# A change to a kernel

A Trainium2 kernel in raw Bass. Each change is traced through the code before it is run; then its result is given, and at the end why.

## The inputs

From the reference program:

~~~python
D_MODEL = 1024
BATCH = 1
SEQ = 256
DEPTH = 1
GDN_HEADS = 8
GDN_DK = 128
GDN_DV = 128
GDN_CONV = 4
GDN_CHUNK = 64
NSA_HEADS = 8
NSA_GROUPS = 2
NSA_DH = 128
CMP_BLOCK = 32
CMP_STRIDE = 16
CMP_HIDDEN = 256
SEL_BLOCK = 64
SEL_TOPN = 16
WINDOW = 512
NSA_Q_BLOCK = 32
FORCE_BONUS = 1000.0
REL_BUCKETS = 32
REL_MAX_DIST = 1024
FFN_HIDDEN = ((8 * D_MODEL + 3 * 256 - 1) // (3 * 256)) * 256
NORM_EPS = 1e-6
GDN_QK_W = GDN_HEADS * GDN_DK
GDN_V_W = GDN_HEADS * GDN_DV
NSA_W = NSA_HEADS * NSA_DH
NSA_KV_W = NSA_GROUPS * NSA_DH
IN_SPLITS = (GDN_QK_W, GDN_QK_W, GDN_V_W, GDN_V_W, GDN_HEADS, GDN_HEADS,
             NSA_W, 6 * NSA_KV_W, 3 * NSA_HEADS, 2 * D_MODEL)
IN_WIDTH = sum(IN_SPLITS)
kernel_name = "hybrid_gdn_nsa_gated_merge_swiglu"
_drawn_inputs = setup_inputs
def setup_inputs(seed: int = 0) -> dict:
    key = jax.random.key(seed)
    ks = jax.random.split(key, 21)
    L = DEPTH
    f32 = jnp.float32
    def nrm(k, shape, scale):
        return jax.random.normal(k, shape, f32) * scale
    dt = jnp.exp(jax.random.uniform(ks[5], (L, GDN_HEADS), f32, math.log(1e-3), math.log(1e-1)))
    return {
        "x": nrm(ks[0], (BATCH, SEQ, D_MODEL), 1.0),
        "norm1_w": 1.0 + nrm(ks[1], (L, D_MODEL), 0.02),
        "w_in": nrm(ks[2], (L, D_MODEL, IN_WIDTH), D_MODEL ** -0.5),
        "conv_w": nrm(ks[3], (L, GDN_CONV, 2 * GDN_QK_W + GDN_V_W), GDN_CONV ** -0.5),
        "a_log": jnp.log(jax.random.uniform(ks[4], (L, GDN_HEADS), f32, 1.0, 16.0)),
        "dt_bias": dt + jnp.log(-jnp.expm1(-dt)),
        "gdn_norm_w": 1.0 + nrm(ks[6], (L, GDN_DV), 0.02),
        "cmp_pe": nrm(ks[7], (L, 2, CMP_BLOCK, NSA_DH), 0.02),
        "cmp_w1": nrm(ks[8], (L, 2, CMP_BLOCK * NSA_DH, CMP_HIDDEN), (CMP_BLOCK * NSA_DH) ** -0.5),
        "cmp_w2": nrm(ks[9], (L, 2, CMP_HIDDEN, NSA_DH), CMP_HIDDEN ** -0.5),
        "q_norm_w": 1.0 + nrm(ks[10], (L, NSA_DH), 0.02),
        "k_norm_w": 1.0 + nrm(ks[11], (L, 3, NSA_DH), 0.02),
        "rel_bias": nrm(ks[12], (REL_BUCKETS, NSA_HEADS), 0.5),
        "w_proj_a": nrm(ks[13], (L, GDN_V_W, D_MODEL), GDN_V_W ** -0.5),
        "w_proj_b": nrm(ks[14], (L, NSA_W, D_MODEL), NSA_W ** -0.5),
        "w_out": nrm(ks[15], (L, D_MODEL, D_MODEL), D_MODEL ** -0.5),
        "norm2_w": 1.0 + nrm(ks[16], (L, D_MODEL), 0.02),
        "w_gate": nrm(ks[17], (L, D_MODEL, FFN_HIDDEN), D_MODEL ** -0.5),
        "w_up": nrm(ks[18], (L, D_MODEL, FFN_HIDDEN), D_MODEL ** -0.5),
        "w_down": nrm(ks[19], (L, FFN_HIDDEN, D_MODEL), FFN_HIDDEN ** -0.5),
    }
def setup_inputs(seed=0):
    import zlib
    import numpy as np
    out = dict(_drawn_inputs(seed))
    spreads = {}
    factors = {'norm1_w': 4.28,
     'gdn_norm_w': 8.0,
     'cmp_pe': 43.521,
     'q_norm_w': 8.0,
     'k_norm_w': 8.0,
     'norm2_w': 13.517,
     'rel_bias': 4.98}
    for name, (base, spread) in spreads.items():
        noise = np.random.default_rng([zlib.crc32(name.encode()), seed]).standard_normal(out[name].shape)
        drawn = base * np.exp(spread * noise) if base else spread * noise
        out[name] = jnp.asarray(drawn.astype(out[name].dtype))
    for name, factor in factors.items():
        out[name] = (out[name] * factor).astype(out[name].dtype)
    return out
~~~

## The kernel

This version passes the check below. Parts that the changes do not touch are left out, as marked.

~~~python
import math
from contextlib import ExitStack
import concourse.bass as bass
import numpy as np
from concourse import mybir
D_MODEL, SEQ = 1024, 256
HEADS, DH = 8, 128
GROUPS = 2
CMP_BLOCK, CMP_STRIDE, CMP_HIDDEN = 32, 16, 256
NCMP = SEQ // CMP_STRIDE - CMP_BLOCK // CMP_STRIDE + 1
CONV = 4
REL_BUCKETS, REL_MAX_DIST = 32, 1024
FFN = ((8 * D_MODEL + 3 * 256 - 1) // (3 * 256)) * 256
EPS = 1e-6
P = 128
TT = SEQ // P
KT = D_MODEL // P
CW = 256
# ... lines 19 to 28 left out
ROW_N1, ROW_N2, ROW_GDN, ROW_QN, ROW_KN, ROW_PE = 0, KT, 2 * KT, 2 * KT + 1, 2 * KT + 2, 2 * KT + 5
NROWS = ROW_PE + 2 * CMP_BLOCK
# ... lines 31 to 46 left out
CHUNKS = weight_chunks()
# ... lines 48 to 51 left out
UNSPLIT = ("cmpk", "cmpv")
# ... lines 53 to 56 left out
BANK_USE, COPY_NO, BANK_USER = {}, {}, []
# ... lines 58 to 66 left out
NRAW = 3
# ... lines 68 to 73 left out
SPLIT = [n for n, (k, _) in enumerate(CHUNKS) if k not in UNSPLIT]
# ... lines 75 to 84 left out
GRING = 3
# ... lines 86 to 133 left out
def hybrid_block(nc, x, norm1_w, w_in, conv_w, a_log, dt_bias, gdn_norm_w, cmp_pe, cmp_w1, cmp_w2,
# ... lines 135 to 139 left out
    with ctx:
# ... lines 141 to 152 left out
        NSPL = 2
        raw = [own(f"raw{i}", [P, KT, CW]) for i in range(NRAW)]
        w_hi = [own(f"w_hi{i}", [P, KT, CW], f32r) for i in range(NSPL)]
        w_lo = [own(f"w_lo{i}", [P, KT, CW], f32r) for i in range(NSPL)]
# ... lines 157 to 172 left out
        x_sb = ar(0, "x_sb", (P, TT, D_MODEL))
        xn_sb = ar(1, "xn_sb", (P, TT, D_MODEL))
# ... lines 175 to 223 left out
        ones = own("ones", [P, 4])
# ... lines 225 to 231 left out
        cols_b = own("cols_b", [P, NROWS])
# ... lines 233 to 244 left out
        warm = own("warm", [P, 1])
        scol = {n: own("s_" + n, [P, 8]) for n in ("c", "d", "x", "nm", "se", "fac")}
        xs = own("xs", [P, TT, 3])
        kcT = own("kcT", [P, GROUPS, 32])
        ps = [ctx.enter_context(nc.psum_tensor(f"ps{i}", [P, 512], f32)) for i in range(8)]
        stream_ps = ps[0:2]
        first_ps = [ps[0][:, 0:SEQ], ps[6][:, 0:SEQ]]
        gdn_ps, row_ps = ps[2:5], ps[2:6]
        log_ps, pt_ps, pv_ps = ps[5], ps[6], ps[7]
        def sem(name):
            return ctx.enter_context(nc.semaphore(name))
        raw_in = [sem(f"raw_in{i}") for i in range(NRAW + 1)]
# ... lines 257 to 264 stand in the diff
        x_tile = [sem(f"x_tile{t}") for t in range(TT)]
        n1_in, bias_mm, bias_set = sem("n1_in"), sem("bias_mm"), sem("bias_set")
        vec_in, ident_in, const_in, levels_in, small_in, misc_in = sem("vec_in"), sem("ident_in"), sem("const_in"), sem("levels_in"), sem("small_in"), sem("misc_in")
        bias_out, bias_in = sem("bias_out"), sem("bias_in")
        csum_mm, csum_out, csum_tr = sem("csum_mm"), sem("csum_out"), sem("csum_tr")
        xres_in, out_done = sem("xres_in"), sem("out_done")
# ... lines 271 to 277 stand in the diff
        g_mm = sem("g_mm")
        g_out = [sem(f"g_out{i}") for i in range(GRING)]
        et_ready, kf_ready, ss_ready, on_ready = (sem(n) for n in (
            "et_ready", "kf_ready", "ss_ready", "on_ready"))
        o_scaled = sem("o_scaled")
# ... lines 283 to 304 left out
        def wait_lo(eng, s):
            if s == 0:
                eng.wait_ge(first_lo, 2)
                eng.wait_ge(second_lo, 1)
            else:
                eng.wait_ge(lo_done, s)
        def wait_bank(eng, n, t=0):
            kind, i = CHUNKS[n]
# ... lines 313 to 319 left out
            m, part = BANK_USER[BANK_USE[n] + t - 2]
            kind, i = CHUNKS[m]
            if kind in COPIED:
                eng.wait_ge(copied, COPY_NO[m] + part + 1)
            elif kind in ("mga", "mgb"):
                eng.wait_ge(mg_done, i + part + 1 + (4 if kind == "mgb" else 0))
            else:
                eng.wait_ge({"gz": zs_done, "pa": pa_done, "pb": pb_read, "wo": x1_done}[kind], i + part + 1)
# ... lines 328 to 330 left out
        def chunk_source(n):
            kind, i = CHUNKS[n]
            wide = lambda w, c: w.rearrange("(k p) n -> p k n", p=P)[:, :, c:c + CW]
            first = {"gk": GK, "gq": GQ, "gv": GV, "gz": GZ, "nq": NQ, "kc": NKV, "vc": NKV + KV_W, "ks": NKV + 2 * KV_W,
                     "vs": NKV + 3 * KV_W, "kw": NKV + 4 * KV_W, "vw": NKV + 5 * KV_W, "mga": MGATE, "mgb": MGATE + D_MODEL}
            if is_wide(n):
                w, c0 = (w_in[0], first[kind]) if kind in first else ({"pa": w_proj_a, "pb": w_proj_b, "wo": w_out}[kind][0], 0)
                c0 += i // 2 * 2 * CW
                k0 = i % 2 * KT // 2
                return [(None, w.rearrange("(k p) n -> p k n", p=P)[:, k0:k0 + KT // 2, c0:c0 + 2 * CW])]
            if kind in first:
                return [(slice(0, CW), wide(w_in[0], first[kind] + i * CW))]
            if kind in ("pa", "pb", "wo"):
                return [(slice(0, CW), wide({"pa": w_proj_a, "pb": w_proj_b, "wo": w_out}[kind][0], i * CW))]
            if kind in ("cmpk", "cmpv"):
                w = cmp_w1[0, 0 if kind == "cmpk" else 1].rearrange("(j p) n -> p j n", p=P)
                return [(slice(0, CW), w[:, i * KT:(i + 1) * KT, :])]
            if kind == "gu":
                return [(slice(0, P), w_gate[0].rearrange("(k p) n -> p k n", p=P)[:, :, i * P:(i + 1) * P]),
                        (slice(P, CW), w_up[0].rearrange("(k p) n -> p k n", p=P)[:, :, i * P:(i + 1) * P])]
            return [(None, w_down[0].rearrange("(k p) n -> p k n", p=P)[:, 2 * i:2 * i + 2, :])]
# ... lines 352 to 354 left out
        def loads_before(n):
            return sum(len(chunk_source(m)) for m in range(n + 1) if RAW_OF[m] == RAW_OF[n])
# ... lines 357 to 359 left out
        def level_columns(name):
            return {f"X{LEVELS - 1}": slice(0, P // 2), f"Z{LEVELS - 1}": slice(P // 2, P)}.get(name, slice(0, P))
        def level_tiles(l):
            s = P // 2
            if l < LEVELS - 1:
                return [(slice(s * d, s * d + s),) * 2 for d in range(P // s)]
            return [(slice(0, P // 2), slice(P // 2, P))]
        def problems(t, b):
            return t[:, 4 * b:4 * b + 4, :]
        def window(c, r, g):
            dst = flat[:].rearrange("p j (g n) -> p j g n", g=GROUPS)[:, 16 * r:16 * r + 16, g, 0:NCMP]
            src = cmp_raw[:, c, g, :].rearrange("p (n j) -> p j n", j=CMP_STRIDE)[:, :, r:r + NCMP]
            e = cols_b[:, ROW_PE + c * CMP_BLOCK + r * 16:ROW_PE + c * CMP_BLOCK + (r + 1) * 16]
            return dst, src, e.unsqueeze(2).to_broadcast([P, 16, NCMP])
        def pcol(name, b):
            return col[name][:, 2 * b:2 * b + 2, :].rearrange("p h t -> p (h t)")
        def wide_col(name, b):
            return pcol(name, b).unsqueeze(2).to_broadcast([P, 4, P])
        block = ctx.enter_context(nc.Block())
        @block.sync
        def _(sp):
# ... lines 381 to 386 stand in the diff
                    sp.wait_ge(csum_mm, 2)
                if m is not None:
                    if m in SPLIT_NO:
                        sp.wait_ge(hi_done, SPLIT_NO[m] + 1)
                        wait_lo(sp, SPLIT_NO[m])
                    else:
                        sp.wait_ge(half_done, 2 * m + 2)
                for where, src in chunk_source(n):
# ... lines 395 to 411 stand in the diff
                sp.dma_start(out[0].rearrange("(t p) d -> p t d", p=P)[:, t, c], out_sb[:, t, c]).then_inc(out_done, 16)
            sp.wait_ge(out_done, 16 * len(OUT_PIECES))
        @block.gpsimd
        def _(pool):
            nc.gpsimd.memset(ones[:], 1.0).then_inc(ones_set, 1)
# ... lines 417 to 426 left out
            pool.wait_ge(hi_done, 1)
            nc.gpsimd.tensor_tensor(w_lo[0][:, KT // 2:, :], raw[0][:, KT // 2:, :], w_hi[0][:, KT // 2:, :].bitcast(f32),
                                    ALU.subtract).then_inc(second_lo, 1)
            for k in range(8):
# ... lines 431 to 433 left out
                src = (kT if k < 4 else qT)[:, 4 * (k % 4):4 * (k % 4) + 4, :]
                nc.gpsimd.tensor_tensor(csq[k % 4][:].rearrange("p a (t c) -> p (a t) c", t=TT), src, src, ALU.mult).then_inc(conv_sq, 1)
# ... lines 436 to 442 left out
            for r in range(2):
                for g in range(GROUPS):
                    dst, src, e = window(0, r, g)
                    nc.gpsimd.tensor_tensor(dst, src, e, ALU.add).then_inc(flat_done, 1)
# ... lines 447 to 463 left out
            pool.wait_ge(hi_done, SPLIT_NO[AHEAD[-1]] + 1)
# ... lines 465 to 494 left out
        def _(act):
            count = [0]
            def link(ins):
                count[0] += 1
                ins.then_inc(act_step, 1)
                act.wait_ge(act_step, count[0])
            act.dma_start(rows_b[ROW_N1:ROW_N1 + KT, :], norm1_w[0].rearrange("(k p) -> k p", p=P)).then_inc(n1_in, 16)
            act.dma_start(rows_a[:], conv_w[0].rearrange("j (c p) -> (j c) p", p=P)).then_inc(vec_in, 16)
            act.dma_start(rows_b[ROW_N2:ROW_N2 + KT, :], norm2_w[0].rearrange("(k p) -> k p", p=P)).then_inc(vec_in, 16)
            act.dma_start(rows_b[ROW_GDN:ROW_GDN + 1, :], gdn_norm_w).then_inc(vec_in, 16)
# ... lines 505 to 512 stand in the diff
                if s >= NSPL:
# ... lines 514 to 535 stand in the diff
                act.wait_ge(small_in, 32)
                nc.scalar.activation(wsm_hi[:], wsm[:], ACT.Copy).then_inc(pre_act, 1)
            def small_out():
                act.wait_ge(pre_pe, 4)
                nc.scalar.activation(small_ch[:], ps[7][0:NSMALL, 0:SEQ], ACT.Copy).then_inc(small_raw, 1)
            def small_gates():
                act.wait_ge(cols_ready, 1)
                link(nc.scalar.activation(col["t0"][:], col["t0"][:], ACT.Exp))
                act.wait_ge(misc_in, 80)
                nc.scalar.activation(par[:, 0, :], par[:, 0, :], ACT.Exp)
                nc.scalar.activation(col["t0"][:], col["t0"][:], ACT.Ln, bias=ones[:, 0:1]).then_inc(pre_act, 1)
            def decay_factors():
                act.wait_ge(cols_ready, 2)
                nc.scalar.activation(col["eg"][:], col["gc"][:], ACT.Exp)
                nc.scalar.activation(col["kf"][:], col["gl"][:], ACT.Exp)
                nc.scalar.activation(col["beta"][:], small[:, :, HEADS:2 * HEADS].rearrange("p t h -> p h t"), ACT.Tanh, scale=0.5)
                nc.scalar.activation(gates[:], small[:, :, 2 * HEADS:], ACT.Tanh, scale=0.5).then_inc(pre_act, 1)
            def decays():
                for b in range(NB):
                    wait_use(act, "row", b)
                    nc.scalar.activation(problems(ET, b), problems(ET, b), ACT.Exp, scale=-1.0).then_inc(et_ready, 1)
            def evacuate(n, steps="ab"):
                kind, i = CHUNKS[n]
                if kind == "gu" and "a" in steps:
                    for half, (part, copied_one) in enumerate(((gsum, gside), (usum, uside))):
                        act.wait_ge(half_done, 2 * n + 1 + half)
                        if i >= 2:
                            act.wait_ge(gu_done, i - 1)
                        nc.scalar.activation(part[i % 2][:], gu_banks(i)[half][:, SEQ:], ACT.Copy).then_inc(copied_one, 1)
                    if i == 0:
                        act.wait_ge(rows_mm, 1)
                        nc.scalar.activation(rstd_rows[:], ps[6][:, 0:SEQ], ACT.Copy).then_inc(rows_out, 1)
# ... lines 568 to 578 left out
                act.wait_ge(half_done, 2 * n + 2)
                if kind in ("gk", "gq", "gv"):
# ... lines 581 to 588 left out
                    for a in range(2):
                        part = first_ps[a] if n == 0 else bank[:, a, :]
# ... lines 591 to 606 left out
            def evacuate_wide(n, t):
                kind, i = CHUNKS[n]
                j = i - 1 + t
                if kind == "nq":
# ... lines 611 to 616 left out
                    for q in range(4):
                        h = 2 * (i - 1) + q
                        nc.scalar.activation(sc[0][:, q // 2, q % 2 * P:(q % 2 + 1) * P], bank[:, q * P:(q + 1) * P], ACT.Square,
                                             accum_out=col["rn"][:, h, t:t + 1]).then_inc(nq_sq, 1)
# ... lines 621 to 674 left out
            def gdn(name, blocks):
                if name == "row":
                    return
                for b in blocks:
                    u = stage_use(name, b)
                    bank, done = gdn_ps[u % GRING], g_out[u % GRING]
# ... lines 681 to 690 left out
                    elif name == "v1":
                        act.wait_ge(g_mm, u + 1)
                        link(nc.scalar.activation(problems(AXb, b)[:, 1:4:2, :], b4[:, 0:2, :], ACT.Copy))
                        for hh in range(2):
                            h = 2 * b + hh
                            ins = nc.scalar.activation(problems(Db, b)[:, 2 * hh + 1, :], b4[:, 2 + hh, :], ACT.Copy,
                                                       scale=col["gl"][:, h, 1:2])
# ... lines 698 to 704 left out
            def misc(m):
                if m in (TURN_KS, TURN_KW):
# ... lines 707 to 709 left out
                    nc.scalar.activation(dst, log_ps[:].rearrange("p (t g c) -> p t g c", t=TT, g=GROUPS), ACT.Copy,
                                         scale=wk[:, 1 + j:2 + j]).then_inc(m_out, 1)
                elif m == TURN_KC:
                    act.wait_ge(m_pe, m + 1)
                    act.wait_ge(ones_set, 3)
                    nc.scalar.activation(kcT[:, :, 0:NCMP], log_ps[:, 0:32].rearrange("p (g c) -> p g c", g=GROUPS)[:, :, 0:NCMP],
                                         ACT.Copy, scale=wk[:, 0:1]).then_inc(m_out, 1)
# ... lines 717 to 726 left out
                elif m == LOGITS_C:
                    act.wait_ge(m_pe, m + 1)
                    nc.scalar.activation(sc[0][:].rearrange("p a c -> p (a c)"), log_ps[:], ACT.Copy).then_inc(m_out, 1)
                elif m == TURN_PC:
                    act.wait_ge(m_pe, m + 1)
                    nc.scalar.activation(pcT[:], log_ps[:].rearrange("p (a c) -> p a c", a=2 * TT), ACT.Copy).then_inc(m_out, 1)
            def hidden(c):
                act.wait_ge(hid_mm, c + 1)
                nc.scalar.activation(hid[:, c, :, :].rearrange("p a m -> p (a m)"), ps[6][:, CW:CW + 64], ACT.Tanh, scale=0.5).then_inc(hid_th, 1)
            def unit(i):
                if i < len(UNITS):
# ... lines 738 to 740 left out
                    for a in range(2):
                        nc.scalar.activation(sc[i % 3][:, a, 0:w], sc[i % 3][:, a, 0:w], ACT.Exp,
                                             bias=scol["nm"][:, 2 * (i % 3) + a:2 * (i % 3) + a + 1],
                                             accum_out=scol["se"][:, 2 * (i % 3) + a:2 * (i % 3) + a + 1]).then_inc(e_done, 1)
                if 2 <= i < len(UNITS) + 2:
# ... lines 746 to 751 left out
                    nc.scalar.activation(pt[j % 2][:, 0:nb, :], pt_ps[:].rearrange("p (a c) -> p a c", a=4)[:, 0:nb, :], ACT.Copy).then_inc(t_out, 1)
                if i >= 3:
# ... lines 754 to 756 left out
                    nc.scalar.activation(nqT[:, h, t * P:(t + 1) * P], pv_ps[:, 0:P], ACT.Copy).then_inc(v_out, 1)
            def second_norm(i):
                act.wait_ge(tr_ready, 4 + i + 1)
                for k in (2 * i, 2 * i + 1):
                    nc.scalar.activation(h_hi[:, k, :], ps[2 + k // 2][:, (k % 2) * SEQ:(k % 2 + 1) * SEQ], ACT.Copy,
                                         scale=cols_b[:, ROW_N2 + k:ROW_N2 + k + 1]).then_inc(h_hi_done, 1)
# ... lines 763 to 771 stand in the diff
                        evacuate(n - 1, "a" if n in GU_OPENING else "ab")
                    if CHUNKS[n - 1] in LAST_OF_KIND:
                        evacuate_late(n - 1)
                    if n + 1 < len(CHUNKS) and n not in LATE_IN_SLOT:
                        for m in slot_splits(n):
# ... lines 777 to 781 left out
                    if CHUNKS[n - 1] not in LAST_OF_KIND:
# ... lines 783 to 797 left out
                if n in (6, 10):
                    act.wait_ge(csum_mm, 1 if n == 6 else 2)
                    nc.scalar.activation(csum[:], ps[5][:], ACT.Copy).then_inc(csum_out, 1)
                for half in range(2):
# ... lines 802 to 810 left out
                    if n - 1 in (AT["cmpk", 3], AT["cmpv", 3]) and half == 0:
                        act.wait_ge(half_done, 2 * n)
                        nc.scalar.activation(hid_tok[:], ps[6][:, 0:CW], ACT.Copy).then_inc(hid_raw, 1)
# ... lines 814 to 819 left out
                    if (n, half) == SOFTMAX_C:
                        act.wait_ge(pc_s, 1)
                        nc.scalar.activation(pc[:], pc[:], ACT.Exp).then_inc(pc_e, 1)
                    for b in SPLIT_YA.get((n, half), []):
                        u = stage_use("ot", b)
                        act.wait_ge(g_mm, u + 1)
                        nc.scalar.activation(ya_hi[:, 2 * b:2 * b + 2, :].rearrange("p k c -> p (k c)"), gdn_ps[u % GRING][:], ACT.Copy,
                                             scale=zw[:]).then_inc(ya_hi_done, 1)
# ... lines 828 to 834 left out
                if n == AT["mgb", 0]:
                    act.wait_ge(v_out, len(UNITS))
                    for b in range(NB):
                        nc.scalar.activation(yb_hi[:, 2 * b:2 * b + 2, :], nqT[:, 2 * b:2 * b + 2, :], ACT.Copy).then_inc(yb_hi_done, 1)
        @block.vector
        def _(dve):
            count = [0]
            def link(ins):
# ... lines 843 to 850 stand in the diff
                dve.wait_ge(hi_done, s + 1)
                nc.vector.tensor_tensor(w_lo[s % NSPL][:], raw[RAW_OF[n]][:], w_hi[s % NSPL][:].bitcast(f32),
                                        ALU.subtract).then_inc(lo_done, 1)
            def rsqrt(y, xx, u, done=None):
                link(nc.vector.tensor_scalar(u.bitcast(i32), xx.bitcast(i32), 1, None, ALU.logical_shift_right))
                link(nc.vector.tensor_scalar(y.bitcast(i32), u.bitcast(i32), -1, 0x5F1FFFF9, ALU.mult, ALU.add))
                link(nc.vector.tensor_tensor(u, y, y, ALU.mult))
                link(nc.vector.scalar_tensor_tensor(u, u, -1.0, xx, ALU.mult, ALU.mult))
                link(nc.vector.scalar_tensor_tensor(y, u, RSQ_B, y, ALU.add, ALU.mult))
                link(nc.vector.tensor_tensor(u, y, y, ALU.mult))
                link(nc.vector.scalar_tensor_tensor(u, u, RSQ_A ** 2, xx, ALU.mult, ALU.mult))
                link(nc.vector.scalar_tensor_tensor(u, u, -10.0 / 3.0, u, ALU.add, ALU.mult))
                last = nc.vector.scalar_tensor_tensor(y, u, 5.0, y, ALU.add, ALU.mult)
                if done is None:
                    link(last)
                else:
                    last.then_inc(done, 1)
            def radicand(dst, sums, scale, eps, after=1.0):
                return nc.vector.tensor_scalar(dst, sums, scale * RSQ_C / after ** 2, eps * RSQ_C / after ** 2, ALU.mult, ALU.add)
            def h_low(before, row, tiles=range(KT)):
                for k in tiles:
                    dve.wait_ge(h_hi_done, before + 2 * (k // 2) + 2)
                    nc.vector.scalar_tensor_tensor(h_lo[:, k, :], ps[2 + k // 2][:, (k % 2) * SEQ:(k % 2 + 1) * SEQ],
                                                   cols_b[:, row + k:row + k + 1], h_hi[:, k, :].bitcast(f32),
                                                   ALU.mult, ALU.subtract).then_inc(h_lo_done, 1)
# ... lines 876 to 910 stand in the diff
            def small_split():
                dve.wait_ge(pre_act, 1)
                nc.vector.tensor_tensor(wsm_lo[:], wsm[:], wsm_hi[:].bitcast(f32), ALU.subtract).then_inc(pre_dve, 1)
            def small_columns():
# ... lines 915 to 918 left out
                link(nc.vector.tensor_tensor(col["t1"][:], a, par[:, 1, :].unsqueeze(2).to_broadcast([P, HEADS, TT]), ALU.add))
# ... lines 920 to 922 left out
            def small_gates():
                dve.wait_ge(pre_act, 2)
                link(nc.vector.tensor_tensor(col["t1"][:], col["t1"][:], col["t0"][:], ALU.add))
                nc.vector.scalar_tensor_tensor(col["g"][:], col["t1"][:], -1.0, par[:, 0, :].unsqueeze(2).to_broadcast([P, HEADS, TT]), ALU.mult, ALU.mult).then_inc(pre_dve, 1)
            def decay_factors():
                dve.wait_ge(pre_pe, 5)
# ... lines 929 to 931 left out
                nc.vector.tensor_tensor(col["gl"][:].rearrange("p h t -> p (h t)"), ps[7][:, 400:416],
                                        col["gc"][:].rearrange("p h t -> p (h t)"), ALU.subtract).then_inc(cols_ready, 1)
            def stage_columns():
                dve.wait_ge(pre_act, 3)
                link(nc.vector.tensor_scalar(col["beta"][:], col["beta"][:], 0.5, 0.5, ALU.mult, ALU.add))
# ... lines 937 to 939 left out
                link(nc.vector.tensor_scalar(gates[:], gates[:], 0.5, 0.5, ALU.mult, ALU.add))
            def conv(k):
                dve.wait_ge(copied, k + 1)
                step = [0, 0]
                for j in range(CONV - 1):
                    for a in range(2):
                        acc, src = cacc[k % 2][:, a, :], cin[k % 2]
# ... lines 947 to 959 left out
            def gdn(name, blocks):
                for b in blocks:
                    u = stage_use(name, b)
                    bank, done = gdn_ps[u % GRING], g_out[u % GRING]
# ... lines 964 to 1047 left out
            def flatten():
                dve.wait_ge(copied, COPY_NO[AT["vc", 0]] + 1)
                dve.wait_ge(half_done, 2 * AT["cmpk", 3] + 2)
                for r in range(2):
                    for g in range(GROUPS):
                        dst, src, e = window(1, r, g)
# ... lines 1054 to 1059 left out
            def misc(m):
                if m == W2_K:
                    dve.wait_ge(m_pe, m + 1)
                    link(nc.vector.tensor_copy(kc[:].rearrange("p g d -> p (g d)"), log_ps[0:NCMP, 0:GROUPS * DH]))
                    for g in range(GROUPS):
                        link(nc.vector.tensor_tensor_reduce(sc[0][0:NCMP, 0, 0:DH], kc[:, g, :], kc[:, g, :], 1.0, 0.0, ALU.mult, ALU.add,
                                                            accum_out=scol["d"][0:NCMP, g:g + 1]))
# ... lines 1067 to 1187 left out
            for n in range(len(CHUNKS) + 1):
# ... lines 1189 to 1236 left out
                for half in range(2):
# ... lines 1238 to 1268 left out
                    for b in SPLIT_YA.get((n, half), []):
                        dve.wait_ge(ya_hi_done, b + 1)
                        nc.vector.scalar_tensor_tensor(ya_lo[:, 2 * b:2 * b + 2, :].rearrange("p k c -> p (k c)"), gdn_ps[stage_use("ot", b) % GRING][:], zw[:],
                                                       ya_hi[:, 2 * b:2 * b + 2, :].rearrange("p k c -> p (k c)").bitcast(f32),
                                                       ALU.mult, ALU.subtract).then_inc(ya_lo_done, 1)
# ... lines 1274 to 1283 left out
                if n == AT["mgb", 0]:
                    for b in range(NB):
                        dve.wait_ge(yb_hi_done, b + 1)
                        nc.vector.tensor_tensor(yb_lo[:, 2 * b:2 * b + 2, :], nqT[:, 2 * b:2 * b + 2, :], yb_hi[:, 2 * b:2 * b + 2, :].bitcast(f32), ALU.subtract).then_inc(yb_lo_done, 1)
            for i, (t, c) in enumerate(OUT_PIECES):
                if i < 3:
                    dve.wait_ge(dn_last, i + 1)
                else:
                    dve.wait_ge(half_done, 2 * len(CHUNKS))
                bank = ps[4 + 2 * t + c.start // 512][:, c.start % 512:(c.stop - 1) % 512 + 1]
                nc.vector.scalar_tensor_tensor(out_sb[:, t, c], bank, scol["x"][:, 4 + t:5 + t], x1[:, t, c], ALU.mult, ALU.add).then_inc(fin, 1)
        @block.tensor
        def _(pe):
            def three(pairs, bank, lhs, rhs, start, stop):
                (lh, ll), (rh, rl) = pairs
                pe.matmul(bank, lhs(lh), rhs(rh), start=start, stop=False)
                pe.matmul(bank, lhs(lh), rhs(rl), start=False, stop=False)
# ... lines 1301 to 1342 stand in the diff
                    pe.matmul(ps[7][:, 400 + t:416:2], ones_sq[:], col["g"][:, :, t], start=True, stop=True)
                for b in range(NB):
                    last = pe.matmul(ps[7][32 * b:32 * b + 4, 0:P], pcol("g", b), upper[:], start=True, stop=True)
                last.then_inc(pre_pe, 1)
            def half_chunk(n, half):
                kind, i = CHUNKS[n]
# ... lines 1349 to 1357 stand in the diff
                else:
                    pe.wait_ge(raw_in[RAW_OF[n]], 16 * loads_before(n))
                acts, split = (h_hi, h_lo), None
                if kind == "pa":
                    acts, split = (ya_hi, ya_lo), (ya_hi_done, ya_lo_done)
                if kind == "pb":
                    acts, split = (yb_hi, yb_lo), (yb_hi_done, yb_lo_done)
                if kind == "wo":
                    acts, split = (mix_hi, mix_lo), (mix_hi_done, mix_lo_done)
                if kind in ("cmpk", "cmpv"):
# ... lines 1368 to 1374 left out
                    for j in range(KT):
                        g = 32 * (j % 4)
                        last = pe.matmul(ps[6][g:g + 32, 0:CW], flat[:, i * KT + j, :], raw[RAW_OF[n]][:, j, :],
                                         start=(i == 0 and j < 4), stop=(i == 3 and j >= 4))
                        if j == KT // 2 - 1:
                            last.then_inc(half_done, 1)
# ... lines 1381 to 1393 left out
                elif kind == "gu":
# ... lines 1395 to 1409 left out
                    elif half == 0:
                        row_tiles(0, range(KT - 2))
                        pe.wait_ge(x1_done, 4)
                        to_channels(x1, (KT - 2, KT - 1), tr_ready)
# ... lines 1414 to 1417 left out
                elif is_wide(n):
# ... lines 1419 to 1422 left out
                    for j in range(KT // 2):
                        k = i % 2 * KT // 2 + j
                        if split and i < 2 and half == 0 and k % 2 == 0:
                            for parts in split:
                                pe.wait_ge(parts, k // 2 + 1)
                        last = three((acts, w4), bank, lambda a: a[:, k, half * P:(half + 1) * P], lambda a: a[:, j, :],
                                     k == 0, k == KT - 1)
                else:
                    bank = stream_ps[BANK_USE[n] % 2][:, half * SEQ:(half + 1) * SEQ]
                    if n == 0:
                        if half == 1:
                            return None
                        both = [(o, slice(a * P, (a + 1) * P)) for a, o in enumerate(first_ps)]
                        for k in range(KT):
                            if k < KT // 2:
                                pe.wait_ge(first_hi, k // 2 + 1)
                            else:
                                pe.wait_ge(hi_done, 1)
                            pe.wait_ge(h_hi_done, k + 1)
                            for o, c in both:
                                pe.matmul(o, hi[:, k, c], h_hi[:, k, :], start=(k == 0), stop=False)
                            if k < KT // 2:
                                pe.wait_ge(first_lo, k // 2 + 1)
                                for o, c in both:
                                    pe.matmul(o, lo[:, k, c], h_hi[:, k, :], start=False, stop=False)
# ... lines 1448 to 1454 stand in the diff
                            for k in range(KT // 2, KT):
# ... lines 1456 to 1469 stand in the diff
                        if kind in TOKEN_MAJOR:
                            last = three((acts, (hi, lo)), bank, lambda a: a[:, k, half * P:(half + 1) * P], lambda a: a[:, k, :],
                                         k == 0, k == KT - 1)
                        else:
                            last = three(((hi, lo), acts), bank, lambda a: a[:, k, half * P:(half + 1) * P], lambda a: a[:, k, :],
# ... lines 1475 to 1492 left out
            def decay_rows():
                pe.wait_ge(rows_cum, NB)
                pe.wait_ge(sel_done, 1)
                for q in range(4):
                    for b in range(NB):
                        group = slice(32 * b, 32 * b + 4)
# ... lines 1499 to 1502 left out
            def gdn(name, blocks):
# ... lines 1504 to 1506 left out
                for b in blocks:
# ... lines 1508 to 1520 left out
                    elif name == "knT" or name[0] == "T":
                        if name[0] == "T":
                            src, before = Db, f"Y{name[1:]}"
                        else:
                            src, before = AXb, "kt"
# ... lines 1526 to 1602 left out
            def misc(m):
# ... lines 1604 to 1633 left out
                elif m in (TURN_LC, TURN_PC):
                    for b in range(2 * TT):
                        src = sc[0][:].rearrange("p a c -> p (a c)")[:, b * P:(b + 1) * P] if m == TURN_LC else pc[:, b].rearrange("p c n -> p (c n)")
# ... lines 1637 to 1756 left out
~~~

## The check

Each version is built for the chip and then run in the instruction-level simulator with its race detector on. The run must end, and the outputs must be finite and agree with the reference within bounds. A version can fail by a data race, a semaphore race, a deadlock, NaN or inf, wrong values, a read of memory that it has not written, or a refusal by the build. The simulator fills memory that was never written with NaN and refuses most reads of bytes that still belong to an earlier tile.

## Change 1, to the kernel above

~~~diff
--- before.py
+++ after.py
@@ -257,8 +257,10 @@
         hi_done, lo_done = sem("hi_done"), sem("lo_done")
         first_hi, first_lo, second_lo = sem("first_hi"), sem("first_lo"), sem("second_lo")
         early_hi, early_lo, cols_set = sem("early_hi"), sem("early_lo"), sem("cols_set")
-        raw_first = sem("raw_first")
-        rstd_ready = sem("rstd_ready")
+        raw_first, raw_second = sem("raw_first"), sem("raw_second")
+        root_in, rstd_ready = sem("root_in"), sem("rstd_ready")
+        roots = sem("roots")
+        raw_early = [sem(f"raw_early{i}") for i in range(2)]
         rows_cum, sel_done, et_masked = sem("rows_cum"), sem("sel_done"), sem("et_masked")
         half_done = sem("half_done")
         copied = sem("copied")
@@ -271,7 +273,7 @@
         ones_set, relb_set, d_init = sem("ones_set"), sem("relb_set"), sem("d_init")
         dve_step, act_step = sem("dve_step"), sem("act_step")
         pre_pe, pre_dve, pre_act = sem("pre_pe"), sem("pre_dve"), sem("pre_act")
-        xss, xn_done, xn_late = sem("xss"), sem("xn_done"), sem("xn_late")
+        xss, xn_done, n1_cols = sem("xss"), sem("xn_done"), sem("n1_cols")
         tr_ready, h_hi_done, h_lo_done = sem("tr_ready"), sem("h_hi_done"), sem("h_lo_done")
         conv_acc, conv_done, conv_sq = (sem(n) for n in ("conv_acc", "conv_done", "conv_sq"))
         cols_ready, rk_ready, rq_ready, rn_ready = sem("cols_ready"), sem("rk_ready"), sem("rq_ready"), sem("rn_ready")
@@ -381,6 +383,9 @@
             for t in range(TT):
                 sp.dma_start(x_sb[:, t, :], x[0, t * P:(t + 1) * P, :]).then_inc(x_tile[t], 16)
             sp.dma_start(ident[:], c_ident).then_inc(ident_in, 16)
+            def load_halves(n):
+                for k, landed in ((slice(0, KT // 2), raw_early[n - 1]), (slice(KT // 2, KT), raw_in[n])):
+                    sp.dma_start(raw[n][:, k, :], chunk_source(n)[0][1][:, k, :]).then_inc(landed, 16)
             def load_chunk(n):
                 m = RAW_BEFORE[n]
                 if m is None and n in AHEAD:
@@ -395,17 +400,17 @@
                     r = raw[RAW_OF[n]]
                     dst = r[:, :, where] if where is not None else r[:].rearrange("p k c -> p (k c)").rearrange("p (k c) -> p k c", k=src.shape[1])
                     sp.dma_start(dst, src).then_inc(raw_in[RAW_OF[n]], 16)
-            for k, landed in ((slice(0, KT // 2), raw_first), (slice(KT // 2, KT), raw_in[0])):
+            for k, landed in ((slice(0, 2), raw_first), (slice(2, KT // 2), raw_second), (slice(KT // 2, KT), raw_in[0])):
                 sp.dma_start(raw[0][:, k, :], chunk_source(0)[0][1][:, k, :]).then_inc(landed, 16)
-            sp.wait_ge(n1_in, 16)
-            sp.wait_ge(vec_in, 96)
-            load_chunk(1)
+            sp.wait_ge(x_tile[1], 16)
+            load_halves(1)
+            load_halves(2)
             sp.dma_start(upper[:], c_upper).then_inc(const_in, 16)
-            load_chunk(2)
+            load_chunk(3)
             wi = w_in[0].rearrange("(k p) n -> p k n", p=P)
             sp.dma_start(wsm[:, :, 0:2 * HEADS], wi[:, :, GA:GA + 2 * HEADS]).then_inc(small_in, 16)
             sp.dma_start(wsm[:, :, 2 * HEADS:], wi[:, :, NGATE:NGATE + 3 * HEADS]).then_inc(small_in, 16)
-            for n in range(3, len(CHUNKS)):
+            for n in range(4, len(CHUNKS)):
                 load_chunk(n)
             for i, (t, c) in enumerate(OUT_PIECES):
                 sp.wait_ge(fin, i + 1)
@@ -505,8 +510,18 @@
             act.dma_start(rows_b[ROW_QN:ROW_QN + 1, :], q_norm_w).then_inc(vec_in, 16)
             act.dma_start(rows_b[ROW_KN:ROW_KN + 3, :], k_norm_w[0]).then_inc(vec_in, 16)
             act.dma_start(rows_b[ROW_PE:NROWS, :], cmp_pe[0].rearrange("c j d -> (c j) d")).then_inc(vec_in, 16)
+            def split_hi_halves(n):
+                act.wait_ge(raw_early[n - 1], 16)
+                if n >= NSPL:
+                    act.wait_ge(half_done, 2 * SPLIT[n - NSPL] + 2)
+                nc.scalar.activation(w_hi[n % NSPL][:, 0:KT // 2, :], raw[n][:, 0:KT // 2, :], ACT.Copy).then_inc(early_hi, 1)
+                act.wait_ge(raw_in[n], 16)
+                nc.scalar.activation(w_hi[n % NSPL][:, KT // 2:, :], raw[n][:, KT // 2:, :], ACT.Copy).then_inc(hi_done, 1)
             def split_hi(n):
                 if n not in SPLIT_NO:
+                    return
+                if n == 2:
+                    split_hi_halves(n)
                     return
                 s = SPLIT_NO[n]
                 act.wait_ge(raw_in[RAW_OF[n]], 16 * loads_before(n))
@@ -514,22 +529,27 @@
                     act.wait_ge(half_done, 2 * SPLIT[s - NSPL] + 2)
                 nc.scalar.activation(w_hi[s % NSPL][:], raw[RAW_OF[n]][:], ACT.Copy).then_inc(hi_done, 1)
             act.wait_ge(ones_set, 1)
-            nc.scalar.activation(warm[:], ones[:, 0:1], ACT.Exp)
+            nc.scalar.activation(warm[:], ones[:, 0:1], ACT.Sqrt)
+            act.wait_ge(root_in, 1)
+            nc.scalar.activation(scol["x"][:, 4:5], scol["x"][:, 0:1], ACT.Sqrt).then_inc(roots, 1)
             act.wait_ge(x_tile[1], 16)
-            nc.scalar.activation(xn_sb[:, 1, 512:], x_sb[:, 1, 512:], ACT.Square, accum_out=scol["c"][:, 2:3]).then_inc(xss, 1)
-            act.wait_ge(rstd_ready, 1)
-            nc.scalar.activation(xn_sb[:, 1, 0:512], x_sb[:, 1, 0:512], ACT.Copy, scale=scol["x"][:, 5:6]).then_inc(xn_done, 1)
+            nc.scalar.activation(xn_sb[:, 1, :], x_sb[:, 1, :], ACT.Square, accum_out=scol["c"][:, 2:3]).then_inc(xss, 1)
+            act.wait_ge(root_in, 2)
+            nc.scalar.activation(scol["x"][:, 5:6], scol["x"][:, 1:2], ACT.Sqrt).then_inc(roots, 1)
+            act.wait_ge(pre_pe, 1)
+            nc.scalar.activation(cols_b[:, ROW_N1:ROW_N1 + KT], ps[7][:, P + ROW_N1:P + ROW_N1 + KT], ACT.Copy).then_inc(n1_cols, 1)
             act.wait_ge(raw_first, 16)
             nc.scalar.activation(w_hi[0][:, 0:2, :], raw[0][:, 0:2, :], ACT.Copy).then_inc(first_hi, 1)
             for k in range(KT):
                 if k == 2:
+                    act.wait_ge(raw_second, 16)
                     nc.scalar.activation(w_hi[0][:, 2:KT // 2, :], raw[0][:, 2:KT // 2, :], ACT.Copy).then_inc(first_hi, 1)
                 if k == 4:
                     act.wait_ge(raw_in[0], 16)
                     nc.scalar.activation(w_hi[0][:, KT // 2:, :], raw[0][:, KT // 2:, :], ACT.Copy).then_inc(hi_done, 1)
                 act.wait_ge(tr_ready, k // 2 + 1)
                 if k == 0:
-                    act.wait_ge(pre_dve, 2)
+                    act.wait_ge(n1_cols, 1)
                 nc.scalar.activation(h_hi[:, k, :], ps[2 + k // 2][:, (k % 2) * SEQ:(k % 2 + 1) * SEQ], ACT.Copy,
                                      scale=cols_b[:, ROW_N1 + k:ROW_N1 + k + 1]).then_inc(h_hi_done, 1)
             def small_split():
@@ -763,9 +783,7 @@
             for n in range(len(CHUNKS) + 1):
                 kind, i = CHUNKS[n] if n < len(CHUNKS) else (None, 0)
                 if n == 0:
-                    act.wait_ge(raw_in[1], 16)
-                    for k, done in ((slice(0, KT // 2), early_hi), (slice(KT // 2, KT), hi_done)):
-                        nc.scalar.activation(w_hi[1][:, k, :], raw[1][:, k, :], ACT.Copy).then_inc(done, 1)
+                    split_hi_halves(1)
                 else:
                     conv_phase = n <= FIRST_STAGE_SLOT
                     if not conv_phase and n != AT["gu", 1]:
@@ -843,8 +861,16 @@
                 count[0] += 1
                 ins.then_inc(dve_step, 1)
                 dve.wait_ge(dve_step, count[0])
+            def split_lo_halves(n):
+                for k, split, parts, done in ((slice(0, KT // 2), early_hi, n, early_lo), (slice(KT // 2, KT), hi_done, n + 1, lo_done)):
+                    dve.wait_ge(split, parts)
+                    nc.vector.tensor_tensor(w_lo[n % NSPL][:, k, :], raw[n][:, k, :], w_hi[n % NSPL][:, k, :].bitcast(f32),
+                                            ALU.subtract).then_inc(done, 1)
             def split_lo(n):
                 if n not in SPLIT_NO:
+                    return
+                if n == 2:
+                    split_lo_halves(n)
                     return
                 s = SPLIT_NO[n]
                 dve.wait_ge(raw_in[RAW_OF[n]], 16 * loads_before(n))
@@ -876,35 +902,43 @@
             nc.vector.memset(cin[0][:, :, 0:3], 0.0)
             nc.vector.memset(cin[1][:, :, 0:3], 0.0).then_inc(pre_dve, 1)
             dve.wait_ge(x_tile[0], 16)
-            link(nc.vector.tensor_tensor_reduce(xn_sb[:, 0, :], x_sb[:, 0, :], x_sb[:, 0, :], 1.0, 0.0, ALU.mult, ALU.add,
-                                                accum_out=scol["x"][:, 0:1]))
-            dve.wait_ge(x_tile[1], 16)
-            nc.vector.tensor_tensor_reduce(xn_sb[:, 1, 0:512], x_sb[:, 1, 0:512], x_sb[:, 1, 0:512], 1.0, 0.0, ALU.mult, ALU.add,
+            nc.vector.tensor_tensor_reduce(xn_sb[:, 0, :], x_sb[:, 0, :], x_sb[:, 0, :], 1.0, 0.0, ALU.mult, ALU.add,
                                            accum_out=scol["c"][:, 1:2]).then_inc(xss, 1)
+            dve.wait_ge(xss, 1)
+            def mean_square(t):
+                nc.vector.tensor_scalar(scol["x"][:, t:t + 1], scol["c"][:, t + 1:t + 2], 1.0 / D_MODEL, EPS,
+                                        ALU.mult, ALU.add).then_inc(root_in, 1)
+            def one_over_root(t):
+                square, root, part = (scol["x"][:, c + t:c + t + 1] for c in (0, 4, 6))
+                y = scol["x"][:, 2 + t:3 + t]
+                dve.wait_ge(roots, t + 1)
+                link(nc.vector.reciprocal(y, root))
+                link(nc.vector.scalar_tensor_tensor(part, square, y, y, ALU.mult, ALU.mult))
+                link(nc.vector.scalar_tensor_tensor(part, part, -10.0 / 3.0, part, ALU.add, ALU.mult))
+                nc.vector.scalar_tensor_tensor(y, part, 5.0, y, ALU.add, ALU.mult).then_inc(rstd_ready, 1)
+            def scale_x(t, c):
+                dve.wait_ge(rstd_ready, t + 1)
+                nc.vector.tensor_scalar(xn_sb[:, t, 512 * c:512 * c + 512], x_sb[:, t, 512 * c:512 * c + 512],
+                                        scol["x"][:, 2 + t:3 + t], 3.0 / 8.0, ALU.mult, ALU.mult).then_inc(xn_done, 1)
+            mean_square(0)
+            one_over_root(0)
+            scale_x(0, 0)
             dve.wait_ge(xss, TT)
-            link(nc.vector.tensor_tensor(scol["x"][:, 1:2], scol["c"][:, 1:2], scol["c"][:, 2:3], ALU.add))
-            link(radicand(scol["x"][:, 2:4], scol["x"][:, 0:2], 1.0 / D_MODEL, EPS))
-            rsqrt(scol["x"][:, 4:6], scol["x"][:, 2:4], scol["x"][:, 6:8], rstd_ready)
-            dve.wait_ge(rstd_ready, 1)
-            nc.vector.tensor_scalar(xn_sb[:, 0, :], x_sb[:, 0, :], scol["x"][:, 4:5], None, ALU.mult).then_inc(xn_done, 1)
-            dve.wait_ge(pre_pe, 1)
-            nc.vector.tensor_copy(cols_b[:, ROW_N1:ROW_N1 + KT], ps[7][:, P + ROW_N1:P + ROW_N1 + KT]).then_inc(pre_dve, 1)
-            nc.vector.tensor_scalar(xn_sb[:, 1, 512:], x_sb[:, 1, 512:], scol["x"][:, 5:6], None, ALU.mult).then_inc(xn_late, 1)
-            dve.wait_ge(pre_dve, 2)
+            mean_square(1)
+            scale_x(0, 1)
+            one_over_root(1)
+            scale_x(1, 0)
+            scale_x(1, 1)
+            dve.wait_ge(n1_cols, 1)
             for q in range(2):
                 dve.wait_ge(first_hi, q + 1)
                 nc.vector.tensor_tensor(w_lo[0][:, 2 * q:2 * q + 2, :], raw[0][:, 2 * q:2 * q + 2, :], w_hi[0][:, 2 * q:2 * q + 2, :].bitcast(f32),
                                         ALU.subtract).then_inc(first_lo, 1)
                 h_low(0, ROW_N1, (2 * q, 2 * q + 1))
             h_low(0, ROW_N1, range(KT // 2, KT))
+            split_lo_halves(1)
             dve.wait_ge(pre_pe, 3)
             link(nc.vector.tensor_copy(cols_b[:, ROW_N2:], ps[7][:, P + ROW_N2:P + NROWS]))
-            for k, split, done in ((slice(0, KT // 2), early_hi, early_lo), (slice(KT // 2, KT), None, lo_done)):
-                if split is not None:
-                    dve.wait_ge(split, 1)
-                else:
-                    dve.wait_ge(hi_done, 2)
-                nc.vector.tensor_tensor(w_lo[1][:, k, :], raw[1][:, k, :], w_hi[1][:, k, :].bitcast(f32), ALU.subtract).then_inc(done, 1)
             nc.vector.tensor_copy(cols_a[:], ps[7][:, 0:CONV * 24]).then_inc(cols_set, 1)
             link(nc.vector.tensor_scalar(wk[:], cols_b[:, ROW_KN:ROW_KN + 3], cols_b[:, ROW_QN:ROW_QN + 1], DH ** -0.5, ALU.mult, ALU.mult))
             link(nc.vector.tensor_scalar(zw[:], cols_b[:, ROW_GDN:ROW_GDN + 1], 0.5, None, ALU.mult))
@@ -1301,42 +1335,42 @@
                 return pe.matmul(bank, lhs(ll), rhs(rh), start=False, stop=stop)
             def transpose(o, i, n=P):
                 return pe.transpose(o, i, ident[0:n, 0:n])
-            def to_channels(src, tiles, turned):
+            def to_channels(src, tiles, turned, tokens=range(TT)):
                 for k in tiles:
-                    for t in range(TT):
+                    for t in tokens:
                         o = (k % 2) * SEQ + t * P
                         last = transpose(ps[2 + k // 2][:, o:o + P], src[:, t, k * P:(k + 1) * P])
-                    if k % 2:
+                    if k % 2 and turned is not None:
                         last.then_inc(turned, 1)
             def keep_busy(times):
                 for _ in range(times):
                     pe.matmul(ps[0][:, 0:P], ones_sq[:], ones_sq[:], start=True, stop=True)
             pe.wait_ge(ones_set, 2)
-            keep_busy(30)
+            keep_busy(14)
             pe.wait_ge(ident_in, 16)
             pe.wait_ge(n1_in, 16)
             transpose(ps[7][:, P + ROW_N1:P + ROW_N1 + KT], rows_b[ROW_N1:ROW_N1 + KT, :], KT).then_inc(pre_pe, 1)
-            keep_busy(6)
-            pe.wait_ge(xn_done, TT)
-            to_channels(xn_sb, range(KT // 2), tr_ready)
-            pe.wait_ge(xn_late, 1)
-            to_channels(xn_sb, range(KT // 2, KT), tr_ready)
+            keep_busy(3)
+            for t in range(TT):
+                for c in range(2):
+                    pe.wait_ge(xn_done, 2 * t + c + 1)
+                    to_channels(xn_sb, range(c * KT // 2, (c + 1) * KT // 2), tr_ready if t == TT - 1 else None, (t,))
             def row_columns():
-                pe.wait_ge(pre_dve, 2)
+                pe.wait_ge(n1_cols, 1)
                 pe.wait_ge(vec_in, 96)
                 transpose(ps[7][:, 0:CONV * 24], rows_a[:], CONV * 24).then_inc(pre_pe, 1)
                 transpose(ps[7][:, P:P + NROWS], rows_b[:], NROWS).then_inc(pre_pe, 1)
             def small_columns():
                 pe.wait_ge(pre_act, 1)
                 pe.wait_ge(cols_set, 1)
-                pe.wait_ge(pre_dve, 3)
+                pe.wait_ge(pre_dve, 2)
                 for k in range(KT):
                     last = three(((wsm_hi, wsm_lo), (h_hi, h_lo)), ps[7][0:NSMALL, 0:SEQ],
                                  lambda a: a[:, k, :], lambda a: a[:, k, :], k == 0, k == KT - 1)
                 last.then_inc(pre_pe, 1)
             def decay_columns():
                 pe.wait_ge(const_in, 16)
-                pe.wait_ge(pre_dve, 4)
+                pe.wait_ge(pre_dve, 3)
                 pe.wait_ge(ones_set, 2)
                 for t in range(TT):
                     pe.matmul(ps[7][:, 384 + t:400:2], upper[:], col["g"][:, :, t], start=True, stop=True)
@@ -1349,9 +1383,10 @@
                 if n in SPLIT_NO:
                     s = SPLIT_NO[n]
                     hi, lo = w_hi[s % NSPL], w_lo[s % NSPL]
-                    if half == 0 and n > 1:
+                    if half == 0 and n > 2:
                         pe.wait_ge(hi_done, s + 1)
                         wait_lo(pe, s)
+                    if half == 0 and n > 1:
                         wait_bank(pe, n)
                 elif half != cmp_half(n):
                     return None
@@ -1448,7 +1483,7 @@
                             pe.wait_ge(h_lo_done, k + 1)
                             for o, c in both:
                                 pe.matmul(o, hi[:, k, c], h_lo[:, k, :], start=False, stop=False)
-                            if k == 2:
+                            if k == KT - 1:
                                 row_columns()
                         pe.wait_ge(second_lo, 1)
                         for o, c in both:
@@ -1456,14 +1491,14 @@
                                 last = pe.matmul(o, lo[:, k, c], h_hi[:, k, :], start=False, stop=(k == KT - 1))
                             last.then_inc(half_done, 1)
                         return None
-                    if n == 1 and half == 0:
+                    if n in (1, 2) and half == 0:
                         for k in range(KT):
                             if k == 0:
-                                pe.wait_ge(early_hi, 1)
-                                pe.wait_ge(early_lo, 1)
+                                pe.wait_ge(early_hi, n)
+                                pe.wait_ge(early_lo, n)
                             if k == KT // 2:
-                                pe.wait_ge(hi_done, 2)
-                                wait_lo(pe, 1)
+                                pe.wait_ge(hi_done, n + 1)
+                                wait_lo(pe, n)
                             last = three(((hi, lo), acts), bank, lambda a: a[:, k, 0:P], lambda a: a[:, k, :], k == 0, k == KT - 1)
                         return last
                     for k in range(KT):
~~~

### Trace

**Step 1. Hunks in order.**
- Semaphores: `raw_second`, `root_in`, `roots`, two `raw_early` and `n1_cols` are new. `xn_late` goes.
- SP: `load_halves` for chunks 1 and 2; chunk 0 in three pieces; waits on `n1_in`/`vec_in` replaced by `x_tile[1]`; `load_chunk(3)` moves ahead of the `wsm` loads.
- ACT: `split_hi_halves`; two Sqrt activations on `scol["x"]`; a whole-row Square; the `cols_b` N1 copy from `ps[7]`; `raw_second`.
- ACT slot 0 calls `split_hi_halves(1)`.
- DVE: `split_lo_halves`; a new norm chain; `xn_sb` scaled in four pieces.
- PE: fewer warm-up matmuls, transposes per token tile, `n1_cols`, `pre_dve` thresholds down by one, `row_columns` at k = 7, chunk 2 in halves.

**Step 2. SP loads.** Chunk 0: k 0:2 to `raw_first`, 2:4 to `raw_second`, 4:8 to `raw_in[0]`, one DMA of 16 each. Chunk 1: 0:4 to `raw_early[0]`, 4:8 to `raw_in[1]`; chunk 2 uses `raw_early[1]` and `raw_in[2]`. No semaphore has two of these DMAs in flight, so 16 means landed. Does the later `16 * loads_before(n)` still count right? `raw_in[1]` gets one increment of 16 for chunk 1, as before, so its next user's 32 holds.

The removed `sp.wait_ge(vec_in, 96)` protected nothing else: PE itself waits `n1_in` 16 and `vec_in` 96 before reading `rows_a` and `rows_b`.

**Step 3. Does `load_chunk(3)` before `wsm` make a cycle?** It goes to `raw[0]` and waits `hi_done` 1 and `wait_lo(sp, 0)`, meaning `first_lo` 2 and `second_lo` 1. Those come from ACT's opening loop, DVE's q loop and the pool's subtract. Printed lines show none needing `small_in` first; only `small_split` waits for it, and it is defined after the opening loop. The overwrite of `raw[0]` follows all its readers: the `first_hi` copies and DVE's subtracts through `first_lo`, the last copy through `hi_done`, the pool's read through `second_lo`.

**Step 4. Norm chain.** DVE reduces `x_sb[:, 0, :]` into `scol["c"][:, 1:2]`, incrementing `xss`, then waits `xss` 1. Can ACT's Square meet that wait instead? ACT reaches Square only past `act.wait_ge(root_in, 1)`, and that increment is `mean_square(0)`, after DVE's wait. Only DVE's own increment can satisfy it.

`mean_square(0)` writes x column 0; ACT waits `root_in` 1 and writes column 4; DVE waits `roots` 1. Reciprocal goes to column 2, part to column 6. The read of column 0 by DVE is ordered behind its write through `root_in` and `roots`. Every intermediate is linked, and the last write increments `rstd_ready`, which `scale_x` waits for.

For t = 1: `xss` 2 orders `scol["c"][:, 2:3]`; columns 1, 5, 3, 7 are used, disjoint from t = 0. `root_in` 2 and `roots` 2 each come from a single engine in order.

Values: u = square·y² ≈ 1, then (u − 10/3)·u + 5 = 8/3, times 3/8 in `scale_x` gives 1. Thus `xn` is x/√(mean+EPS). The polynomial also corrects a loosely fitted root, which matters since the Trainium skill (ScalarE: Activation LUTs) gives Sqrt a wide error budget.

**Step 5. `xn_sb` and `x_sb`.** DVE lost `dve.wait_ge(x_tile[1], 16)`. Its first read of `x_sb[:, 1]` is `scale_x(1, 0)`, past `xss` 2, whose ACT increment follows ACT's own wait on `x_tile[1]`. That same wait orders the Square's scratch write of `xn_sb[:, 1, :]` before DVE's overwrite. The scratch in `xn_sb[:, 0, :]` precedes `xss` 1. No gap here.

**Step 6. Transposes.** `xn_done` runs 1 to 4 for (0,0), (0,1), (1,0), (1,1), all from DVE; PE waits `2 * t + c + 1`, giving the same order. c = 0 covers k 0..3, which is columns 0..511. With t = 0, `turned` is None; with t = 1, k = 1, 3, 5, 7 increment `tr_ready` to 4. At `tr_ready` 1, `ps[2]` has both token tiles of k 0 and 1, and the remaining transposes of this step go to `ps[3]` and up; no bank is read while being written. Nothing accumulates between transposes, so their clearing of bits is harmless (the Trainium skill's PSUM page allows packed transposes). The total of 4 still fits `tr_ready, 4 + i + 1` later.

**Step 7. `cols_b` and `ps[7]`.** ACT copies after `pre_pe` 1, and PSUM is legal for ACT. ACT's own scale read, DVE's `h_low` and PE's overwrite in `row_columns` all wait `n1_cols` 1. DVE's later copy starts at ROW_N2 = 8, disjoint from 0:8.

With one `pre_dve` increment gone: memset 1, `small_split` 2, `small_gates` 3. PE's waits became 2 and 3, in line. Unprinted waits on `pre_dve`, `xn_done` or `rstd_ready`, if any, are not shown.

**Step 8. `row_columns` at k = 7.** PE needs `h_lo_done` 8 first. DVE finishes `h_low`, runs `split_lo_halves(1)`, then waits `pre_pe` 3. Does that wait on PE? It needs `early_hi` 1 and `hi_done` 2 from ACT slot 0, which begins with `split_hi_halves(1)` after `h_hi`; with n = 1 < NSPL it waits only on loads. PE needs `vec_in` and `n1_cols`. No cycle. `cols_set` still follows `pre_pe` 3. The open groups of chunk 0 sit in `ps[0]` and `ps[6]`, away from `ps[7]`.

**Step 9. Chunk 0 in ACT/DVE.** `first_hi` 1 after `raw_first`; `first_hi` 2 after `raw_second`; DVE's subtracts wait q + 1. Each half reads only landed bytes.

**Step 10. Chunk 2 in halves.** ACT: `raw_early[1]`, `half_done` ≥ 2·SPLIT[0] + 2 = 2, `w_hi[0]` 0:4, `early_hi` 2; then `raw_in[2]`, `hi_done` 3. Is `w_hi[0]` free at `half_done` 2? Both bank tails of chunk 0 have incremented, and PE waited `first_lo` and `second_lo`, so DVE and pool readers are done.

DVE: `early_hi` 2 gives `w_lo[0]` 0:4 and `early_lo` 2; `hi_done` 3 gives `lo_done` 2. PE at n = 2 waits 2, 2, then `hi_done` 3 and `wait_lo(pe, 2)`, which is `lo_done` 2. For n = 1 the values are 1, 1, 2, 1. Half 1 follows half 0 on PE and needs nothing more. `wait_bank` survives under `n > 1`.

Reloads: chunk 4 into `raw[1]` waits `hi_done` 2 and `lo_done` 1, chunk 5 into `raw[2]` waits 3 and 2. These are the second-half increments, and both engines are FIFO, so the first halves are covered. The exact RAW_OF and CHUNKS tables are left out; the split numbering is consistent with identity for 0..2.

**Step 11. Weighing.** No fault appears in printed lines. The riskiest new access is the write of `w_hi[0]`/`w_lo[0]` for chunk 2 in halves, closed by `act.wait_ge(half_done, 2 * SPLIT[n - NSPL] + 2)` and passed to DVE through `early_hi`. The residual risk is an unprinted wait on a renumbered semaphore. The forecast is a pass.

Verdict before the run: it passes the check (chance of passing: 86 in 100).

### Result

The version passed the check. It also gave the right result on a Trainium2 chip.

## Why change 1 passed

A near version failed with a semaphore race:

~~~text
SemaphoreRace: Activation (I-623) waits for semaphore $112 raw_first >= 16, which can be met by SP (I-180) (incremented it to 16) and also by SP (I-181) (incremented it to 32): on hardware the wait may pass after either.
~~~

From that version to this one:

~~~diff
--- before.py
+++ after.py
@@ -258,5 +258,5 @@
         first_hi, first_lo, second_lo = sem("first_hi"), sem("first_lo"), sem("second_lo")
         early_hi, early_lo, cols_set = sem("early_hi"), sem("early_lo"), sem("cols_set")
-        raw_first = sem("raw_first")
+        raw_first, raw_second = sem("raw_first"), sem("raw_second")
         root_in, rstd_ready = sem("root_in"), sem("rstd_ready")
         roots = sem("roots")
@@ -401,5 +401,5 @@
                     dst = r[:, :, where] if where is not None else r[:].rearrange("p k c -> p (k c)").rearrange("p (k c) -> p k c", k=src.shape[1])
                     sp.dma_start(dst, src).then_inc(raw_in[RAW_OF[n]], 16)
-            for k, landed in ((slice(0, 2), raw_first), (slice(2, KT // 2), raw_first), (slice(KT // 2, KT), raw_in[0])):
+            for k, landed in ((slice(0, 2), raw_first), (slice(2, KT // 2), raw_second), (slice(KT // 2, KT), raw_in[0])):
                 sp.dma_start(raw[0][:, k, :], chunk_source(0)[0][1][:, k, :]).then_inc(landed, 16)
             sp.wait_ge(x_tile[1], 16)
@@ -543,5 +543,5 @@
             for k in range(KT):
                 if k == 2:
-                    act.wait_ge(raw_first, 32)
+                    act.wait_ge(raw_second, 16)
                     nc.scalar.activation(w_hi[0][:, 2:KT // 2, :], raw[0][:, 2:KT // 2, :], ACT.Copy).then_inc(first_hi, 1)
                 if k == 4:
~~~

The easiest place to break was the load of chunk 0, now cut into three DMAs: `((slice(0, 2), raw_first), (slice(2, KT // 2), raw_second), (slice(KT // 2, KT), raw_in[0]))`. SP issues the first two back to back with no wait between them, and ACT reads `raw[0][:, 0:2, :]` as soon as its wait passes.

In the near version both DMAs increment `raw_first`, and ACT waits for 16 and later 32. The message names that wait: Activation I-623, `raw_first >= 16`, can be met by SP I-180 (to 16) and also by I-181 (to 32). The skill page on DMA gives the rule: a DMA's 16 is made of increments from engines that finish independently, and two DMAs in flight on one semaphore can fill a count before the earlier one has landed. ACT could then split k 0:2 from bytes not yet written. The wait for 32 was sound, since it needs both.

Here `act.wait_ge(raw_first, 16)` and `act.wait_ge(raw_second, 16)` each have one DMA behind them, so 16 means that piece is complete. `raw_early` does the same for the first halves of chunks 1 and 2, and `raw_in[1]` and `raw_in[2]` for the second halves.

The trace in hindsight. Step 2 decided it: it lists `raw_first`, `raw_second` and `raw_in[0]` with one DMA each and concludes that 16 means landed. Step 9 adds the matching waits on ACT and DVE.

In step 7, "disjoint from 0:8" is right for the columns, and the counts 2 and 3 for `pre_dve` agree with the diff.

Steps 7 and 10 rested on left-out lines: other waits on renumbered semaphores, and the tables behind `RAW_OF` and `SPLIT`. The pass shows that, in the simulator, no such wait stalls or races; the chip run gave the right result too.

To carry over. When one load is cut into several DMAs so that a consumer can start on the first piece, check that each piece in flight has its own semaphore, or that the consumer waits only for the full sum.
